# A change to a kernel

A Trainium2 kernel in Tile. Each change is traced through the code before it is run; then its result is given, and at the end why.

## The inputs

From the reference program:

~~~python
D_MODEL = 1024
BATCH = 1
SEQ = 256
DEPTH = 1
CTX_LEN = 256
GRID_W = 64
EPS = 1e-6
ATT_HEADS = 8
ATT_KV_HEADS = 2
ATT_GROUP = ATT_HEADS // ATT_KV_HEADS
HEAD_DIM = 64
WINDOW = 128
ATT_BLOCK = 128
ROPE_BASE = 10000.0
AXIS_ROT = HEAD_DIM // 2
GLA_HEADS = 4
GLA_DK = 64
GLA_DV = 128
GLA_RANK = 16
GLA_TAU = 16.0
GLA_CHUNK = 64
N_EXPERTS = 32
TOP_K = 4
D_FF = D_MODEL
SWIGLU_ALPHA = 1.702
SWIGLU_LIMIT = 7.0
MOE_BLOCK = 256
ATT_W = ATT_HEADS * HEAD_DIM
ATT_KV_W = ATT_KV_HEADS * HEAD_DIM
GLA_K_W = GLA_HEADS * GLA_DK
GLA_V_W = GLA_HEADS * GLA_DV
IN_SPLITS = (ATT_W, ATT_KV_W, ATT_KV_W, GLA_K_W, GLA_K_W, GLA_V_W, GLA_V_W, GLA_RANK, GLA_RANK, D_MODEL, D_MODEL)
C_IN = sum(IN_SPLITS)
kernel_name = 'hybrid_swa_gla_moe_dit_layer'
_drawn_inputs = setup_inputs
def setup_inputs(seed: int = 0) -> dict:
    key = jax.random.key(seed)
    ks = jax.random.split(key, 26)
    D = D_MODEL
    def nrm(k, shape, scale):
        return jax.random.normal(k, shape, jnp.float32) * scale
    return {
        'x': nrm(ks[0], (BATCH, SEQ, D), 1.0),
        'c': nrm(ks[1], (BATCH, D), 1.0),
        'ctx': nrm(ks[2], (BATCH, CTX_LEN, D), 1.0),
        'c_ctx': nrm(ks[3], (D,), 1.0),
        'w_mod': nrm(ks[4], (DEPTH, D, 6 * D), 0.5 * D ** -0.5),
        'b_mod': nrm(ks[5], (DEPTH, 6 * D), 0.02),
        'norm1': 1.0 + nrm(ks[6], (DEPTH, D), 0.02),
        'norm2': 1.0 + nrm(ks[7], (DEPTH, D), 0.02),
        'w_in': nrm(ks[8], (DEPTH, D, C_IN), D ** -0.5),
        'q_norm': 1.0 + nrm(ks[9], (DEPTH, HEAD_DIM), 0.02),
        'k_norm': 1.0 + nrm(ks[10], (DEPTH, HEAD_DIM), 0.02),
        'attn_sink': nrm(ks[11], (DEPTH, ATT_HEADS), 0.5),
        'w_alpha_f': nrm(ks[12], (DEPTH, GLA_RANK, GLA_K_W), GLA_RANK ** -0.5),
        'b_alpha_f': nrm(ks[13], (DEPTH, GLA_K_W), 0.1),
        'w_alpha_b': nrm(ks[14], (DEPTH, GLA_RANK, GLA_K_W), GLA_RANK ** -0.5),
        'b_alpha_b': nrm(ks[15], (DEPTH, GLA_K_W), 0.1),
        'gla_norm': 1.0 + nrm(ks[16], (DEPTH, GLA_DV), 0.02),
        'w_branch_attn': nrm(ks[17], (DEPTH, ATT_W, D), ATT_W ** -0.5),
        'w_branch_gla': nrm(ks[18], (DEPTH, GLA_V_W, D), GLA_V_W ** -0.5),
        'w_out': nrm(ks[19], (DEPTH, D, D), D ** -0.5),
        'w_router': nrm(ks[20], (DEPTH, D, N_EXPERTS), D ** -0.5),
        'b_router': nrm(ks[21], (DEPTH, N_EXPERTS), 0.01),
        'w_exp_in': nrm(ks[22], (DEPTH, N_EXPERTS, D, 2 * D_FF), D ** -0.5),
        'b_exp_in': nrm(ks[23], (DEPTH, N_EXPERTS, 2 * D_FF), 0.02),
        'w_exp_out': nrm(ks[24], (DEPTH, N_EXPERTS, D_FF, D), D_FF ** -0.5),
        'b_exp_out': nrm(ks[25], (DEPTH, N_EXPERTS, D), 0.02),
    }
def setup_inputs(seed=0):
    import zlib
    import numpy as np
    out = dict(_drawn_inputs(seed))
    spreads = {}
    factors = {'norm1': 5.628,
     'norm2': 14.253,
     'q_norm': 8.0,
     'k_norm': 8.0,
     'attn_sink': 8.0,
     'w_alpha_f': 3.387,
     'b_alpha_f': 7.138,
     'w_alpha_b': 2.835,
     'b_alpha_b': 6.562,
     'gla_norm': 8.0,
     'b_router': 50.217,
     'b_exp_in': 31.187,
     'b_exp_out': 64.0}
    for name, (base, spread) in spreads.items():
        noise = np.random.default_rng([zlib.crc32(name.encode()), seed]).standard_normal(out[name].shape)
        drawn = base * np.exp(spread * noise) if base else spread * noise
        out[name] = jnp.asarray(drawn.astype(out[name].dtype))
    for name, factor in factors.items():
        out[name] = (out[name] * factor).astype(out[name].dtype)
    return out
~~~

## The kernel

This version passes the check below. Parts that the changes do not touch are left out, as marked.

~~~python
import numpy as np
import concourse.bass as bass
import concourse.tile as tile
from concourse import mybir
from concourse.bass import ds
F32 = mybir.dt.float32
F32R = mybir.dt.float32r
BF16 = mybir.dt.bfloat16
U8 = mybir.dt.uint8
U32 = mybir.dt.uint32
I32 = mybir.dt.int32
AF = mybir.ActivationFunctionType
ALU = mybir.AluOpType
AX = mybir.AxisListType
PSUM = bass.MemoryType.PSUM
DRAM = bass.MemoryType.DRAM
P = 128
D = 1024
KB = D // P
NE = 32
CAP = 64
EPS = 1e-6
LV = (64, 32, 16, 8, 4, 2, 1)
NLV = len(LV)
NLC = 2 * NLV + 1
def _shape_constants():
# ... lines 27 to 36 left out
    iot = np.tile(np.arange(32, dtype=f), (P, 1))
    slot = np.tile(np.arange(1, CAP + 1, dtype=f), (P, 1))
# ... lines 39 to 44 left out
    qf, kf, qb, kb = [], [], [], []
# ... lines 46 to 57 left out
    oth = [tt > ii, tt < ii, np.ones((P, P), bool)]
# ... lines 59 to 62 left out
def layer(tc, t, dbg=None):
# ... lines 64 to 67 left out
    def dump(name, ap):
        if dbg and name in dbg:
            sp.dma_start(dbg[name], ap)
    cst = es.enter_context(tc.tile_pool(name="cst", bufs=1))
    dram = es.enter_context(tc.tile_pool(name="dram", bufs=1, space=DRAM))
    wp = es.enter_context(tc.tile_pool(name="wp", bufs=2))
    NRAW = 4
    split_pool = [None]
    def raw_load(src, name):
        r = wp.tile(list(src.shape), F32, tag="raw", name=name, bufs=NRAW)
        sp.dma_start(r, src)
        return r
    def split(r, name, lo_eng=None):
        h = split_pool[0].tile(list(r.shape), F32R, tag="wh", name=name + "h")
        l = split_pool[0].tile(list(r.shape), F32R, tag="wl", name=name + "l")
        act.activation(h, r, AF.Copy)
        (lo_eng or dve).tensor_sub(l, r, h.bitcast(F32))
        return h, l
    def kchunks(w, c0, n, name):
        out = []
        for q in range(w.shape[0] // 512):
            out.append(raw_load(w[q * 512:(q + 1) * 512, c0:c0 + n].rearrange("(k p) n -> p k n", p=P), f"{name}{q}"))
        return out
    cf = cst.tile([P, 544], F32, name="cf")
    cb = cst.tile([P, 640], BF16, name="cb")
# ... lines 93 to 98 left out
    ones = cst.tile([P, P], F32, name="ones")
    dve.memset(ones, 1.0)
    half = cst.tile([P, 32], F32, name="half")
    dve.memset(half, -0.5)
    def rstd(out, ss, n, tmp):
        dve.tensor_scalar(tmp, ss, 1.0 / n, EPS, op0=ALU.mult, op1=ALU.add)
        pool.tensor_tensor(out, tmp, half[:, 0:out.shape[1]], op=ALU.pow)
    mid, sub = ExitStack(), ExitStack()
    bx = mid.enter_context(tc.tile_pool(name="bx", bufs=1))
    split_pool[0] = mid.enter_context(tc.tile_pool(name="spl", bufs=2))
    mx = sub.enter_context(tc.tile_pool(name="mx", bufs=1, side="right"))
    v2n = [0]
    def v2(shape, name, dt=F32):
        v2n[0] += 1
        return mx.tile(shape, dt, tag="v2", name=f"{name}_{v2n[0]}", bufs=8)
    pj = mid.enter_context(tc.tile_pool(name="pj", bufs=4, space=PSUM))
    ms = mid.enter_context(tc.tile_pool(name="ms", bufs=4, space=PSUM))
    def bank(pool_=None, tag="ms", name="b"):
        return (pool_ or ms).tile([P, 512], F32, tag=tag, name=name)
    sm = mx.tile([P, P], F32, name="sm")
# ... lines 119 to 122 left out
    off, at = {}, 0
# ... lines 124 to 128 left out
    for i in range(4):
        src = t["x"][0] if i < 2 else t["ctx"][0]
        xi = mx.tile([P, D], F32, tag="u4", name=f"xin{i}", bufs=2)
        act.dma_start(xi, src[(i % 2) * P:(i % 2 + 1) * P])
        xt.append(xi)
    cbs = mx.tile([P, 640], F32, tag="sq", name="cbs")
# ... lines 135 to 140 left out
    smT = mx.tile([P, at], F32, name="smT")
    dve.tensor_copy(smT, smp[:, 0:at])
    cs = mx.tile([P, 16], F32, name="cs")
# ... lines 144 to 146 left out
    c4 = mx.tile([P, KB, 4], F32R, name="c4")
# ... lines 148 to 150 left out
    ss = mx.tile([P, 4], F32, name="ss")
    rx = mx.tile([P, 4], F32, name="rx")
    tx = mx.tile([P, 4], F32, name="tx")
    xnT = bx.tile([P, KB, 512], F32, tag="t1", name="xnT")
    for i in range(4):
        sq = mx.tile([P, D], F32, tag="sq", name=f"sq{i}")
# ... lines 157 to 178 left out
    m4 = bx.tile([4, 2 * D], F32, tag="acc", name="m4")
# ... lines 180 to 182 left out
    s4 = mx.tile([4, 2], F32, name="s4")
    act.dma_start(s4, t["s4"])
    mtp = bank(name="mtp")
    for n in range(16):
        pe.matmul(mtp[:, 2 * n:2 * n + 2], m4[:, n * P:(n + 1) * P], s4, start=True, stop=True)
    md = mx.tile([P, 16, 2], F32, name="md")
    ob = off["bm"]
    dve.tensor_tensor(md, mtp[:, 0:32].rearrange("p (n s) -> p n s", s=2),
                      smT[:, ob:ob + 16].unsqueeze(2).to_broadcast([P, 16, 2]), op=ALU.add)
    on = off["n1"]
    dve.scalar_tensor_tensor(md[:, 8:16], md[:, 8:16], 1.0,
                             smT[:, on:on + 8].unsqueeze(2).to_broadcast([P, 8, 2]), op0=ALU.add, op1=ALU.mult)
    hh = bx.tile([P, KB, 512], F32R, tag="hh", name="hh")
    hl = bx.tile([P, KB, 512], F32R, tag="hl", name="hl")
    win = t["w_in"][0]
    for k in range(KB):
        hk = v2([P, 512], "hk")
        for s in range(2):
            dve.tensor_scalar(hk[:, s * 256:(s + 1) * 256], xnT[:, k, s * 256:(s + 1) * 256],
                              md[:, 8 + k, s:s + 1], md[:, k, s:s + 1], op0=ALU.mult, op1=ALU.add)
        act.activation(hh[:, k], hk, AF.Copy)
        dve.tensor_sub(hl[:, k], hk, hh[:, k].bitcast(F32))
    mrow = dram.tile([1, 4 * D], F32, name="mrow")
    bml = t["b_mod"]
    def late_mod(half_):
        name = f"ml{half_}"
        acc = bx.tile([P, 2 * D], F32, tag="acc", name=name)
        c0 = 2 * D * (1 + half_)
        for k in range(KB):
            r = raw_load(wmod[k * P:(k + 1) * P, c0:c0 + 2 * D], f"{name}{k}")
            if k == 0:
                act.activation(acc, r, AF.Copy, scale=csv[:, k, 0:1])
            else:
                act.activation(r, r, AF.Copy, scale=csv[:, k, 0:1])
                pool.tensor_add(acc, acc, r)
            yield
        brow = raw_load(bml[:, c0:c0 + 2 * D], name + "b")
        for n in range(4):
            b = bank(pj, "pj", f"{name}p{n}")
            pe.matmul(b[0:1], ones[:, 0:1], acc[:, n * 512:(n + 1) * 512], start=True, stop=True)
            dve.tensor_add(brow[:, n * 512:(n + 1) * 512], b[0:1], brow[:, n * 512:(n + 1) * 512])
        act.dma_start(mrow[:, c0 - 2 * D:c0], brow)
        yield
    from itertools import chain
    late = chain(late_mod(0), late_mod(1))
    def late_step(n=1):
        for _ in range(n):
            next(late, None)
    def proj(c0, n, tiles, ctx_n, name, evac):
        ch = kchunks(win, c0, n, name)
        bs = [bank(pj, "pj", f"{name}_{i}") for i in tiles]
        for q, r in enumerate(ch):
            for kk in range(4):
                k = 4 * q + kk
                if kk % 2 == 0:
                    h, l = split(r[:, kk:kk + 2], f"{name}{k}")
                for a, w, last in ((hh, h, False), (hh, l, False), (hl, h, True)):
                    for i, b in zip(tiles, bs):
                        m = n if i < 2 else ctx_n
                        pe.matmul(b[:, 0:m], a[:, k, i * P:(i + 1) * P], w[:, kk % 2, 0:m],
                                  start=k == 0 and a is hh and w is h, stop=k == KB - 1 and last)
        for i, b in zip(tiles, bs):
            evac(i, b)
    gk = mx.tile([P, 4, 256], F32, tag="gk", name="gk")
    gv = mx.tile([P, 4, 512], F32, name="gv")
    gq = mx.tile([P, 2, 256], F32, tag="gq", name="gq")
    akv = mx.tile([P, 4, 256], F32, name="akv")
    aq = mx.tile([P, 2, 512], F32, tag="u4", name="aq", bufs=2)
    sgr = mx.tile([P, 2, 512], F32, tag="sq", name="sgr")
    def silu(i, c0, src):
        d = sgr[:, i, c0:c0 + 256]
        act.activation(d, src, AF.Tanh, scale=0.5)
        dve.scalar_tensor_tensor(d, d, 1.0, src, op0=ALU.add, op1=ALU.mult)
    def ev1(i, b):
        act.activation(gk[:, i], b[:, 0:256], AF.Copy)
        dve.tensor_copy(gv[:, i, 0:256], b[:, 256:512])
    def ev2(i, b):
        dve.tensor_copy(gv[:, i, 256:512], b[:, 0:256])
        if i < 2:
            silu(i, 0, b[:, 256:512])
    def ev3(i, b):
        dve.tensor_copy(akv[:, i], b[:, 0:256])
        if i < 2:
            act.activation(gq[:, i], b[:, 256:512], AF.Copy)
    def ev4(i, b):
        act.activation(aq[:, i], b, AF.Copy)
    def ev5(i, b):
        silu(i, 256, b[:, 0:256])
    wlr = mx.tile([P, KB, 32], F32, name="wlr")
    act.dma_start(wlr, win[:, 2304:2336].rearrange("(k p) n -> p k n", p=P))
    wlh = mx.tile([P, 2, KB, 32], F32R, name="wlh")
    pool.tensor_copy(wlh[:, 0], wlr)
    pool.tensor_sub(wlh[:, 1], wlr, wlh[:, 0].bitcast(F32))
    wal = mx.tile([33, 512], F32, name="wal")
    dve.memset(wal, 0.0)
# ... lines 278 to 280 left out
    act.dma_start(wal[32:33, 256:512], t["b_alpha_b"])
    proj(1024, 512, (0, 1, 2, 3), 512, "pa", ev1)
    lrp = bank(name="lrp")
    for k in range(KB):
        for x, (w, a) in enumerate(((0, hh), (0, hl), (1, hh))):
            pe.matmul(lrp[0:32], wlh[:, w, k], a[:, k], start=k == 0 and x == 0, stop=k == KB - 1 and x == 2)
    lrT = mx.tile([33, 512], F32, name="lrT")
    dve.memset(lrT[32:33], 1.0)
    act.activation(lrT[0:32], lrp[0:32], AF.Copy)
    clr = bx.tile([P, 33 * P], F32R, tag="lsg", name="clr")
    cls = [raw_load(t["cl"][:, a:min(a + 2048, 33 * P)], f"cl{a}") for a in range(0, 33 * P, 2048)]
    for j, r in enumerate(cls):
        act.activation(clr[:, j * 2048:j * 2048 + r.shape[1]], r, AF.Copy)
    cmk = mx.tile([P, NLV, P], U8, name="cmk")
    cms = raw_load(t["cm"], "cms")
    pool.tensor_copy(cmk, cms.rearrange("p (l n) -> p l n", l=NLV))
    las = bx.tile([P, 2, 4, 512], F32R, tag="t1", name="las")
    for i in range(4):
        zp = bank(name=f"zp{i}")
        pe.matmul(zp, lrT[:, i * P:(i + 1) * P], wal, start=True, stop=True)
        za = v2([P, 512], "za")
        dve.tensor_scalar(za, zp, -1.0, None, op0=ALU.mult)
        dve.tensor_tensor(za, za, zp, op=ALU.min)
        act.activation(za, za, AF.Exp)
        act.activation(za, za, AF.Ln, bias=1.0)
        dve.scalar_tensor_tensor(za, zp, 0.0, za, op0=ALU.min, op1=ALU.subtract)
        act.activation(las[:, 0, i], za, AF.Copy)
        dve.tensor_sub(las[:, 1, i], za, las[:, 0, i].bitcast(F32))
    proj(1536, 512, (0, 1, 2, 3), 256, "pc", ev2)
    late_step(2)
    proj(512, 512, (0, 1, 2, 3), 256, "pb", ev3)
    late_step(2)
    proj(0, 512, (0, 1), 0, "pe", ev4)
    late_step(2)
    lc = lambda d, j, n=1: clr[:, (d * NLC + j) * P:(d * NLC + j + n) * P]
    oth = lambda j: clr[:, (2 * NLC + j) * P:(2 * NLC + j + 1) * P]
    st = {}
    for d in range(2):
        seqs = (2, 3) if d == 0 else (3, 2)
        sp_ = [bank(name=f"st{d}{f}") for f in range(2)]
        lat_i = 0 if d == 0 else 1
        ke = {}
        for i, later in ((seqs[0], seqs[1]), (seqs[1], None), (lat_i, None)):
            eb = bank(name=f"ke{d}{i}")
            mm = [(oth(d), i)] + ([(oth(2), later)] if later is not None else [])
            for x, (cm_, ti) in enumerate(mm):
                for hl_ in range(2):
                    pe.matmul(eb[:, 0:256], cm_, las[:, hl_, ti, d * 256:(d + 1) * 256],
                              start=x == 0 and hl_ == 0, stop=x == len(mm) - 1 and hl_ == 1)
            kf = v2([P, 256], "kf")
            act.activation(kf, eb[:, 0:256], AF.Exp)
            dve.tensor_mul(kf, kf, gk[:, i])
            ke[i] = kf
            for f in range(2):
                pe.matmul(sp_[f][:, 0:256] if i >= 2 else sp_[f][:, 256:512], kf[:, f * P:(f + 1) * P],
                          gv[:, i, f * 256:(f + 1) * 256], start=i == seqs[0] or i < 2, stop=i != seqs[0],
                          skip_group_check=True)
        for f in range(2):
            s = mx.tile([P, 2, 2, P], F32, name=f"S{d}{f}")
            pool.memset(s, 0.0)
            for hd in range(2):
                dve.tensor_copy(s[hd * 64:hd * 64 + 64, :, hd],
                                sp_[f][hd * 64:hd * 64 + 64].rearrange("p (a h n) -> p a h n", a=2, h=2)[:, :, hd])
            st[d, f] = s
    qk, A, qfs = {}, {}, {}
    for i in range(2):
        qkp = bank(name=f"qkp{i}")
        for f in range(2):
            pe.transpose(qkp[:, 2 * f * P:(2 * f + 1) * P], gq[:, i, f * P:(f + 1) * P], ident)
            pe.transpose(qkp[:, (2 * f + 1) * P:(2 * f + 2) * P], gk[:, i, f * P:(f + 1) * P], ident)
        qk[i] = mx.tile([P, 2, 2, P], F32, name=f"qkT{i}")
        qv = qkp.rearrange("p (f w n) -> p f w n", f=2, w=2)
        act.activation(qk[i][:, :, 0], qv[:, :, 0], AF.Copy, scale=0.125)
        dve.tensor_copy(qk[i][:, :, 1], qv[:, :, 1])
    proj(2048, 256, (0, 1), 0, "pd", ev5)
    late_step(1)
    gn = mx.tile([P, P], F32, name="gn")
    act.dma_start(gn, t["gla_norm"].to_broadcast([P, P]))
    dve.tensor_scalar(gn, gn, 0.5, None, op0=ALU.mult)
    dve.tensor_mul(sgr.rearrange("p i (h n) -> p (i h) n", h=4), sgr.rearrange("p i (h n) -> p (i h) n", h=4),
                   gn.unsqueeze(1).to_broadcast([P, 8, P]))
    brT = bx.tile([P, 4, 4, 256], F32R, tag="t1", name="brT")
    og = mx.tile([P, 2, 512], F32, tag="u4", name="og", bufs=2)
    gs = mx.tile([P, 2, 4], F32, name="gs")
    gr_ = mx.tile([P, 2, 4], F32, name="gr_")
    def to_branch(src, i, which):
        b = bank(name=f"tb{which}{i}")
        for k in range(4):
            pe.transpose(b[:, k * P:(k + 1) * P], src[:, k * P:(k + 1) * P], ident)
        bv = b.rearrange("p (k n) -> p k n", k=4)
        h = brT[:, 2 * which, :, i * P:(i + 1) * P]
        act.activation(h, bv, AF.Copy)
        dve.tensor_tensor(brT[:, 2 * which + 1, :, i * P:(i + 1) * P], bv, h.bitcast(F32), op=ALU.subtract)
    def gla_units():
        for i in range(2):
            A[i] = mx.tile([P, 2, 2, P], F32, name=f"A{i}")
            la = lambda d, hl_, f, i=i: las[:, hl_, i, d * 256 + f * P:d * 256 + (f + 1) * P]
            for g in range(4):
                n = 2 if g < 3 else 1
                Es = []
                for f in range(2):
                    qkf = qk[i][:, f]
                    eb = bank(name=f"e{i}{f}{g}")
                    for x in range(4):
                        pe.matmul(eb[:, 0:2 * n * P], la(x // 2, x % 2, f), lc(x // 2, 4 * g, 2 * n), start=x == 0, stop=x == 3)
                    if g == 3:
                        for x in range(4):
                            pe.matmul(eb[:, (2 + x // 2) * P:(3 + x // 2) * P], la(x // 2, x % 2, f), lc(x // 2, 14),
                                      start=x % 2 == 0, stop=x % 2 == 1)
                    E = v2([P, 2, 2, P], f"E{i}{f}{g}")
                    act.activation(E, eb.rearrange("p (l w n) -> p l w n", l=2, w=2), AF.Exp)
                    if g < 3:
                        dve.tensor_mul(E, E, qkf.unsqueeze(1).to_broadcast([P, 2, 2, P]))
                    else:
                        s = st[i, f]
                        col = E[:, 1, 0, P - 1:P] if i == 0 else E[:, 1, 1, 0:1]
                        dve.scalar_tensor_tensor(s[:, 1], s[:, 0], col, s[:, 1], op0=ALU.mult, op1=ALU.add)
                        qf = mx.tile([P, 2, P], F32, name=f"qf{i}{f}")
                        dve.tensor_mul(qf, E[:, 1], qkf[:, 0].unsqueeze(1).to_broadcast([P, 2, P]))
                        qfs[i, f] = qf
                        dve.tensor_mul(E[:, 0], E[:, 0], qkf)
                        dve.tensor_scalar(E[:, 1, 0], qkf[:, 0], 2.0, None, op0=ALU.mult)
                        dve.tensor_copy(E[:, 1, 1], qkf[:, 1])
                    Es.append(E)
                for hd in range(2):
                    lo = hd * 64
                    ab = bank(name=f"a{i}{g}{hd}")
                    for j in range(2):
                        for f in range(2):
                            pe.matmul(ab[:, (2 * j + f) * P:(2 * j + f + 1) * P], Es[f][lo:lo + 64, j, 1],
                                      Es[f][lo:lo + 64, j, 0], start=True, stop=True)
                    for j in range(2):
                        src = ab[:, j * 256:(j + 1) * 256].rearrange("p (f n) -> p f n", f=2)
                        if g + j == 0:
                            act.activation(A[i][:, hd], src, AF.Copy)
                        else:
                            dve.copy_predicated(A[i][:, hd], cmk[:, 2 * g + j - 1].unsqueeze(1).to_broadcast([P, 2, P]), src)
                yield
        for i in range(2):
            ob_ = bank(name=f"og{i}")
            for hd in range(4):
                f, h2_ = hd // 2, hd % 2
                o = ob_[:, hd * P:(hd + 1) * P]
                pe.matmul(o, A[i][:, h2_, f], gv[:, i, hd * P:(hd + 1) * P], start=True, stop=False)
                pe.matmul(o, qfs[i, f][:, 0], st[0, f][:, 0 if i == 0 else 1, h2_], start=False, stop=False)
                pe.matmul(o, qfs[i, f][:, 1], st[1, f][:, 1 if i == 0 else 0, h2_], start=False, stop=True)
            sq = v2([P, 512], f"gsq{i}")
            act.activation(sq, ob_, AF.Square)
            dve.tensor_reduce(gs[:, i], sq.rearrange("p (h n) -> p h n", h=4), axis=AX.X, op=ALU.add)
            dve.tensor_scalar(gs[:, i], gs[:, i], 1.0 / 128, EPS, op0=ALU.mult, op1=ALU.add)
            pool.tensor_tensor(gr_[:, i], gs[:, i], half[:, 0:4], op=ALU.pow)
            dve.tensor_tensor(og[:, i].rearrange("p (h n) -> p h n", h=4), ob_.rearrange("p (h n) -> p h n", h=4),
                              gr_[:, i].unsqueeze(2).to_broadcast([P, 4, P]), op=ALU.mult)
            dve.tensor_mul(og[:, i], og[:, i], sgr[:, i])
            to_branch(og[:, i], i, 1)
            yield
    qn = mx.tile([P, 2, 64], F32, name="qn")
    act.dma_start(qn[:, 0], t["q_norm"].to_broadcast([P, 64]))
    act.dma_start(qn[:, 1], t["k_norm"].to_broadcast([P, 64]))
    snk = mx.tile([P, 8], F32, name="snk")
    act.dma_start(snk, t["attn_sink"].to_broadcast([P, 8]))
    tab = mx.tile([P, 2, 2, 2, 64], F32, name="tab")
    for w in range(2):
        g = qn[:, w]
        gsw = qn[:, w].rearrange("p (a h n) -> p a h n", a=2, h=2)
        dve.tensor_mul(tab[:, w, 0], rc.rearrange("p (i n) -> p i n", i=2), g.unsqueeze(1).to_broadcast([P, 2, 64]))
        for h_ in range(2):
            for i in range(2):
# ... lines 449 to 451 left out
    def rope(dst, src, w, i, nh):
        c_, s_ = tab[:, w, 0, i], tab[:, w, 1, i]
        tmp = v2([P, nh, 64], "rt")
        sv = src.rearrange("p h (a f n) -> p h a f n", a=2, f=2)
        tv = tmp.rearrange("p h (a f n) -> p h a f n", a=2, f=2)
        sw = s_.rearrange("p (a f n) -> p a f n", a=2, f=2)
        for f in range(2):
            dve.tensor_tensor(tv[:, :, :, f], sv[:, :, :, 1 - f],
                              sw[:, :, f].unsqueeze(1).to_broadcast([P, nh, 2, 16]), op=ALU.mult)
        dve.tensor_mul(dst, src, c_.unsqueeze(1).to_broadcast([P, nh, 64]))
        dve.tensor_add(dst, dst, tmp)
    qs = mx.tile([P, 2, 8], F32, name="qs")
    ks = mx.tile([P, 4, 2], F32, name="ks")
    kr = v2([P, 4, 2, 64], "kr")
    qT = mx.tile([P, 4, 2, P], F32, tag="gk", name="qT")
    kT = mx.tile([P, 512], F32, tag="gq", name="kT")
    sq = v2([P, 4, 2, 64], "ksq")
    kv_ = akv[:, :, 0:128].rearrange("p i (h n) -> p i h n", h=2)
    dve.tensor_mul(sq, kv_, kv_)
    dve.tensor_reduce(ks, sq, axis=AX.X, op=ALU.add)
    dve.tensor_scalar(ks, ks, 1.0 / 64, EPS, op0=ALU.mult, op1=ALU.add)
    pool.tensor_tensor(ks.rearrange("p a b -> p (a b)"), ks.rearrange("p a b -> p (a b)"), half[:, 0:8], op=ALU.pow)
    dve.tensor_mul(kr, kv_, ks.unsqueeze(3).to_broadcast([P, 4, 2, 64]))
    kp = bank(name="kp")
    for i in range(4):
        kd = mx.tile([P, 2, 64], F32, tag="kd", name=f"kd{i}", bufs=2)
        if i < 2:
            rope(kd, kr[:, i], 1, i, 2)
        else:
            dve.tensor_mul(kd, kr[:, i], qn[:, 1].unsqueeze(1).to_broadcast([P, 2, 64]))
        pe.transpose(kp[:, i * P:(i + 1) * P], kd.rearrange("p h n -> p (h n)"), ident)
    act.activation(kT, kp, AF.Copy)
    for i in range(2):
        sq = v2([P, 512], f"qsq{i}")
        dve.tensor_mul(sq, aq[:, i], aq[:, i])
        dve.tensor_reduce(qs[:, i], sq.rearrange("p (h n) -> p h n", h=8), axis=AX.X, op=ALU.add)
        dve.tensor_scalar(qs[:, i], qs[:, i], 1.0 / 64, EPS, op0=ALU.mult, op1=ALU.add)
        pool.tensor_tensor(qs[:, i], qs[:, i], half[:, 0:8], op=ALU.pow)
        qr = v2([P, 4, 2, 64], f"qr{i}")
        dve.tensor_tensor(qr.rearrange("p g v n -> p v g n"), aq[:, i].rearrange("p (v g n) -> p v g n", v=2, g=4),
                          qs[:, i].rearrange("p (v g) -> p v g", v=2).unsqueeze(3).to_broadcast([P, 2, 4, 64]), op=ALU.mult)
        qd = v2([P, 8, 64], f"qd{i}")
        rope(qd, qr.rearrange("p g v n -> p (g v) n"), 0, i, 8)
        qp = bank(name=f"qp{i}")
        for g in range(4):
            pe.transpose(qp[:, g * P:(g + 1) * P], qd.rearrange("p h n -> p (h n)")[:, g * P:(g + 1) * P], ident)
        act.activation(qT[:, :, i], qp.rearrange("p (g n) -> p g n", g=4), AF.Copy)
    ao = mx.tile([P, 2, 512], F32, tag="u4", name="ao", bufs=2)
    nsk = mx.tile([P, 8], F32, name="nsk")
    snp = mx.tile([P, 8], F32, name="snp")
    dve.tensor_copy(snp.rearrange("p (g v) -> p v g", v=2), snk.rearrange("p (v g) -> p v g", v=2))
    dve.tensor_scalar(nsk, snp, -1.0, None, op0=ALU.mult)
    def attn_units():
        for i in range(2):
            oc = slice(P, 2 * P) if i == 0 else slice(0, P)
            for g in range(4):
                nm = f"{i}{g}"
                st4 = mx.tile([P, 4, 2], F32, tag="st4", name=f"st4{nm}", bufs=3)
                nmx, den, esk = st4[:, 0], st4[:, 1], st4[:, 2]
                sb = [bank(name=f"s{nm}{v}") for v in range(2)]
                for v in range(2):
                    pe.matmul(sb[v], qT[v * 64:v * 64 + 64, g, i], kT[v * 64:v * 64 + 64], start=True, stop=False,
                              skip_group_check=True)
                for v in range(2):
                    pe.matmul(sb[v][:, oc], identb, far_a if i == 0 else far_b, start=False, stop=True, skip_group_check=True)
                for v in range(2):
                    dve.tensor_reduce(nmx[:, v:v + 1], sb[v], axis=AX.X, op=ALU.max, negate=True)
                dve.scalar_tensor_tensor(nmx, nmx, 0.125, nsk[:, 2 * g:2 * g + 2], op0=ALU.mult, op1=ALU.min)
                dve.tensor_add(esk, nmx, snp[:, 2 * g:2 * g + 2])
                Pm = []
                for v in range(2):
                    p_ = v2([P, 512], f"Pm{nm}{v}")
                    act.activation(p_, sb[v], AF.Exp, bias=nmx[:, v:v + 1], scale=0.125, accum_out=den[:, v:v + 1])
                    Pm.append(p_)
                act.activation(esk, esk, AF.Exp)
                dve.tensor_add(den, den, esk)
                dve.reciprocal(den, den)
                PTs = []
                for v in range(2):
                    pb = bank(name=f"pt{nm}{v}")
                    for b4 in range(4):
                        pe.transpose(pb[:, b4 * P:(b4 + 1) * P], Pm[v][:, b4 * P:(b4 + 1) * P], ident)
                    PT = v2([P, 4, P], f"PT{nm}{v}")
                    pv = pb.rearrange("p (b n) -> p b n", b=4)
                    (act.activation(PT, pv, AF.Copy) if v else dve.tensor_copy(PT, pv))
                    PTs.append(PT)
                ob_ = bank(name=f"o{nm}")
                for v in range(2):
                    for b4 in range(4):
                        pe.matmul(ob_[:, v * 64:(v + 1) * 64], PTs[v][:, b4], akv[:, b4, P + v * 64:P + (v + 1) * 64],
                                  start=b4 == 0, stop=b4 == 3)
                dve.tensor_tensor(ao[:, i].rearrange("p (v g n) -> p g v n", v=2, g=4)[:, g],
                                  ob_[:, 0:P].rearrange("p (v n) -> p v n", v=2),
                                  den.unsqueeze(2).to_broadcast([P, 2, 64]), op=ALU.mult)
                yield
            to_branch(ao[:, i], i, 0)
    ga_, at_ = gla_units(), attn_units()
    done = [False, False]
    while not all(done):
        for j, (u, n) in enumerate(((ga_, 1), (at_, 1))):
            for _ in range(n):
                if not done[j] and next(u, u) is u:
                    done[j] = True
    sg = bx.tile([P, 2, 2 * D], F32, tag="lsg", name="sg")
    for n in range(4):
        def ev(i, b, n=n):
            act.activation(sg[:, i, n * 512:(n + 1) * 512], b, AF.Tanh, scale=0.5)
        proj(2336 + n * 512, 512, (0, 1), 0, f"pg{n}", ev)
        late_step(2)
    late_step(20)
    dump("og", og.rearrange("p i n -> p (i n)"))
    dump("ao", ao.rearrange("p i n -> p (i n)"))
    sub.close()
    keep = es.enter_context(tc.tile_pool(name="keep", bufs=1, side="right"))
    xn = keep.tile([P, 2, D], F32, name="xn")
    tl = ExitStack()
    mx = tl.enter_context(tc.tile_pool(name="tl", bufs=1, side="right"))
    def mm3(bs, ah, al, ks_, r, first, last, name):
        for kk, k in enumerate(ks_):
            if kk % 2 == 0:
                h, l = split(r[:, kk:kk + 2], f"{name}{k}")
            for a, ww, x in ((ah, h, 0), (ah, l, 1), (al, h, 2)):
                for i, b in enumerate(bs):
                    pe.matmul(b, a[:, k, i * P:(i + 1) * P], ww[:, kk % 2], start=first and kk == 0 and x == 0,
                              stop=last and kk == len(ks_) - 1 and x == 2)
    yb = mx.tile([P, 2, D], F32, name="yb")
    for n in range(2):
        for which, w in ((0, t["w_branch_attn"][0]), (1, t["w_branch_gla"][0])):
            r = kchunks(w, n * 512, 512, f"wb{n}{which}")
            bs = [bank(pj, "pj", f"br{n}{which}{i}") for i in range(2)]
            mm3(bs, brT[:, 2 * which], brT[:, 2 * which + 1], range(4), r[0], True, True, f"wb{n}{which}")
            for i in range(2):
                g = sg[:, i, which * D + n * 512:which * D + (n + 1) * 512]
                dst = yb[:, i, n * 512:(n + 1) * 512]
                if which == 0:
                    dve.scalar_tensor_tensor(dst, g, 1.0, bs[i], op0=ALU.add, op1=ALU.mult)
                else:
                    dve.scalar_tensor_tensor(g, g, 1.0, bs[i], op0=ALU.add, op1=ALU.mult)
                    dve.tensor_add(dst, dst, g)
    yh = bx.tile([P, KB, 256], F32R, tag="hh", name="yh")
    yl = bx.tile([P, KB, 256], F32R, tag="hl", name="yl")
# ... lines 593 to 604 left out
    gt = mx.tile([P, 3, D], F32, name="gt")
    act.dma_start(gt, mrow[:, 0:3 * D].rearrange("o (a n) -> o a n", a=3).to_broadcast([P, 3, D]))
    for i in range(2):
        act.dma_start(xn[:, i], t["x"][0][i * P:(i + 1) * P])
    for n in range(2):
# ... lines 610 to 613 left out
        for i in range(2):
            sl = slice(n * 512, (n + 1) * 512)
            tmp = mx.tile([P, 512], F32, tag="xt", name=f"xt{n}{i}", bufs=2)
# ... lines 617 to 619 left out
    h2h = keep.tile([P, 2, D], F32R, name="h2h")
    h2l = keep.tile([P, 2, D], F32R, name="h2l")
    wr = mx.tile([P, KB, NE], F32, name="wr")
    act.dma_start(wr, t["w_router"][0].rearrange("(k p) n -> p k n", p=P))
    br = mx.tile([P, NE], F32, name="br")
    act.dma_start(br, t["b_router"].to_broadcast([P, NE]))
    n2 = mx.tile([P, D], F32, name="n2")
    act.dma_start(n2, t["norm2"].to_broadcast([P, D]))
    dve.scalar_tensor_tensor(n2, gt[:, 2], 1.0, n2, op0=ALU.add, op1=ALU.mult)
    wd = keep.tile([P, 2, NE], F32, name="wd")
    selb = mx.tile([P, 2, NE], BF16, name="selb")
    sel = mx.tile([P, 2, NE], F32, name="sel")
    s2 = mx.tile([P, 2], F32, name="s2")
    r2 = mx.tile([P, 2], F32, name="r2")
    t2 = mx.tile([P, 2], F32, name="t2")
    for i in range(2):
        h2 = mx.tile([P, D], F32, tag="h2", name=f"h2{i}", bufs=2)
# ... lines 637 to 643 left out
        hT = mx.tile([P, KB, P], F32, tag="hT", name=f"hT{i}", bufs=2)
        for g in range(2):
# ... lines 646 to 649 left out
            bv = b.rearrange("p (k n) -> p k n", k=4)
            (act.activation(dst, bv, AF.Copy) if g else dve.tensor_copy(dst, bv))
        for k in range(KB):
            pe.matmul(lp[:, 0:NE], hT[:, k], wr[:, k], start=k == 0, stop=k == KB - 1)
        lg = mx.tile([P, NE], F32, tag="lg", name=f"lg{i}", bufs=2)
        dve.tensor_add(lg, lp[:, 0:NE], br)
        m8 = mx.tile([P, 8], F32, tag="m8", name=f"m8{i}", bufs=2)
        i8 = mx.tile([P, 8], U32, tag="i8", name=f"i8{i}", bufs=2)
        if8 = mx.tile([P, 8], F32, tag="if8", name=f"if8{i}", bufs=2)
# ... lines 659 to 661 left out
        ng = mx.tile([P, 1], F32, tag="ng", name=f"ng{i}", bufs=2)
        dve.tensor_scalar(ng, m8[:, 0:1], -1.0, None, op0=ALU.mult)
        e4 = mx.tile([P, 4], F32, tag="e4", name=f"e4{i}", bufs=2)
        dn = mx.tile([P, 1], F32, tag="dn", name=f"dn{i}", bufs=2)
        act.activation(e4, m8[:, 0:4], AF.Exp, bias=ng, accum_out=dn)
        dve.reciprocal(dn, dn)
        dve.tensor_scalar(e4, e4, dn, None, op0=ALU.mult)
        eq = mx.tile([P, 4, NE], F32, tag="eq", name=f"eq{i}", bufs=2)
        dve.tensor_tensor(eq, iot.unsqueeze(1).to_broadcast([P, 4, NE]), if8[:, 0:4].unsqueeze(2).to_broadcast([P, 4, NE]),
                          op=ALU.is_equal)
        dve.tensor_reduce(sel[:, i], eq.rearrange("p k e -> p e k"), axis=AX.X, op=ALU.add)
        dve.tensor_copy(selb[:, i], sel[:, i])
        dve.tensor_mul(eq, eq, e4.unsqueeze(2).to_broadcast([P, 4, NE]))
        dve.tensor_reduce(wd[:, i], eq.rearrange("p k e -> p e k"), axis=AX.X, op=ALU.add)
    pos = keep.tile([P, 2, NE], F32, name="pos")
    pp = bank(name="pp")
# ... lines 678 to 683 left out
    cnt = keep.tile([P, 1], F32, name="cnt")
    dve.tensor_reduce(cnt, pp[:, 2 * NE:3 * NE], axis=AX.X, op=ALU.max)
    cnti = keep.tile([P, 1], I32, name="cnti")
    dve.tensor_copy(cnti, cnt)
    wdr = keep.tile([P, 2, NE, 2], F32R, name="wdr")
    dve.tensor_copy(wdr[:, :, :, 0], wd)
    dve.tensor_sub(wdr[:, :, :, 1], wd, wdr[:, :, :, 0].bitcast(F32))
    wdT = keep.tile([NE, 2, P], F32, name="wdT")
# ... lines 692 to 703 left out
    mp = mo.enter_context(tc.tile_pool(name="mp", bufs=1))
    split_pool[0] = mo.enter_context(tc.tile_pool(name="spl2", bufs=2))
    yp = mo.enter_context(tc.tile_pool(name="yp", bufs=1, space=PSUM))
    gp = mo.enter_context(tc.tile_pool(name="gp", bufs=2, space=PSUM))
    mi = mo.enter_context(tc.tile_pool(name="mi", bufs=2, space=PSUM))
    b2 = mp.tile([NE, D], F32, name="b2")
    act.dma_start(b2, t["b_exp_out"][0])
    b1T = keep.tile([P, NE, 16], F32, name="b1T")
    b1r = t["b_exp_in"][0].rearrange("e (b p) -> (e b) p", p=P)
    b1p = bank(mi, "mi", "b1p")
    for j in range(4):
        bt = mp.tile([P, P], F32, tag="b1", name=f"b1{j}", bufs=2)
# ... lines 716 to 718 left out
    identr = mp.tile([P, P], F32R, name="identr")
    act.activation(identr, ident, AF.Copy)
    gt2 = keep.tile([P, D], F32, name="gt2")
# ... lines 722 to 727 left out
    GC = (0, D, 512, D + 512)
    GS = 4
    def group_hot(g):
        G = mp.tile([P, 2, GS, 2, CAP], F32R, tag="G", name=f"G{g}", bufs=2)
        for hf in range(2):
            dve.tensor_tensor(G[:, :, :, hf], slot1.unsqueeze(1).unsqueeze(1).to_broadcast([P, 2, GS, CAP]),
                              pos[:, :, g * GS:(g + 1) * GS].unsqueeze(3).to_broadcast([P, 2, GS, CAP]), op=ALU.is_equal)
        xs = mp.tile([P, GS, KB, 2 * CAP], F32R, tag="xs", name=f"xs{g}", bufs=2)
        return G, xs
    def gather(G, xs, k):
        b = bank(mi, "mi", "ga")
        for hf, src in enumerate((h2h, h2l)):
            for i in range(2):
                pe.matmul(b[:, hf * 256:(hf + 1) * 256], src[:, i, k * P:(k + 1) * P], G[:, i, :, 0],
                          start=i == 0, stop=i == 1)
        dst = xs[:, :, k].rearrange("p e (h s) -> p h e s", h=2)
        bv = b.rearrange("p (h e s) -> p h e s", h=2, e=GS)
        (act.activation(dst, bv, AF.Copy) if k % 2 else dve.tensor_copy(dst, bv))
    class Ex:
        pass
    def start(e, G):
# ... lines 749 to 756 left out
        x.st = mp.tile([P, 256], F32R, tag="st", name=f"st{e}", bufs=3)
        act.activation(x.st, b[:, 0:256], AF.Copy)
        x.w = mp.tile([P, 1], F32, tag="ws", name=f"ws{e}", bufs=3)
        dve.tensor_reduce(x.w, b[:, 256:258], axis=AX.X, op=ALU.add)
        x.a = mp.tile([P, KB, 2 * CAP], F32R, tag="a", name=f"a{e}", bufs=2)
        return x
    def load1(e, g):
        return kchunks(w1[e], GC[g], 512, f"w1_{e}_{g}_")
    def load2(e, n):
        return kchunks(w2[e], n * 512, 512, f"w2_{e}_{n}_")
    def big(chunks, lhs, name):
        b = bank(gp, "gu", name)
        for q, r in enumerate(chunks):
            h, l = split(r, f"{name}_{q}")
            for kk in range(4):
                k = 4 * q + kk
                pe.matmul(b, lhs[:, k], h[:, kk], start=k == 0, stop=False)
                pe.matmul(b, lhs[:, k], l[:, kk], start=False, stop=k == KB - 1)
        return b
    def layer1(x, xs, g, ch):
        b = big(ch, xs[:, x.e % GS], f"g{x.e}_{g}")
        gu = mp.tile([P, 512], F32, tag="gu", name=f"gu{x.e}_{g}", bufs=3)
        act.activation(gu, b, AF.Copy)
        return gu
    def fold(x, g, gu):
        b = mi.tile([P, 256], F32, tag="mi", name=f"t{x.e}_{g}")
# ... lines 783 to 785 left out
        o = mp.tile([P, 4, CAP], F32, tag="o1", name=f"o{x.e}_{g}", bufs=3)
        dve.tensor_tensor(o, b.rearrange("p (b s) -> p b s", b=4),
                          b1T[:, x.e, up * 8 + hf * 4:up * 8 + hf * 4 + 4].unsqueeze(2).to_broadcast([P, 4, CAP]), op=ALU.add)
        if not up:
            dve.tensor_scalar(o, o, 7.0, None, op0=ALU.min)
            sg_ = mp.tile([P, 4, CAP], F32, tag="sg", name=f"sg{x.e}_{g}", bufs=2)
# ... lines 792 to 800 left out
    def layer2(x, n, ch):
        b = big(ch, x.a, f"d{x.e}_{n}")
        oh = mp.tile([P, 512], F32R, tag="oh", name=f"oh{x.e}_{n}", bufs=2)
        ol = mp.tile([P, 512], F32R, tag="ol", name=f"ol{x.e}_{n}", bufs=2)
        act.activation(oh, b, AF.Copy, scale=x.w)
        dve.scalar_tensor_tensor(ol, b, x.w, oh.bitcast(F32), op0=ALU.mult, op1=ALU.subtract)
        return oh, ol
    def scatter(x, n, o):
        for i in range(2):
            for q in range(2):
                pe.matmul(ys[i][n], x.st[:, i * P:(i + 1) * P], o[q], start=False,
                          stop=x.e == NE - 1 and q == 1, skip_group_check=True)
# ... lines 813 to 852 left out
    for i in range(2):
        for n in range(2):
            sl = slice(n * 512, (n + 1) * 512)
            tmp = mp.tile([P, 512], F32, tag="gu", name=f"f{i}{n}", bufs=3)
# ... lines 857 to 861 left out
    with tc.If(most > CAP):
        fb = ExitStack()
        fp = fb.enter_context(tc.tile_pool(name="fp", bufs=1))
        fq = fb.enter_context(tc.tile_pool(name="fq", bufs=2, space=PSUM))
        wm = fp.tile([P, 2, NE], F32, name="wm")
        dve.scalar_tensor_tensor(wm, pos, float(CAP), wd, op0=ALU.is_gt, op1=ALU.mult)
        hT = fp.tile([P, KB, 2 * P], F32, name="fhT")
        for i in range(2):
            h2 = fp.tile([P, D], F32, tag="fh2", name=f"fh2{i}")
            dve.tensor_add(h2, h2h[:, i].bitcast(F32), h2l[:, i].bitcast(F32))
            for k in range(KB):
                b = fq.tile([P, 512], F32, tag="fb", name=f"fb{i}{k}")
                pe.transpose(b[:, 0:P], h2[:, k * P:(k + 1) * P], ident)
                dve.tensor_copy(hT[:, k, i * P:(i + 1) * P], b[:, 0:P])
        yf = fp.tile([P, 2, D], F32, name="yf")
        dve.memset(yf, 0.0)
        with tc.For_i(0, NE, 1) as e:
            be = fp.tile([P, 16], F32, name="be")
            dve.tensor_copy(be, b1T[:, ds(e, 1)].rearrange("p o b -> p (o b)"))
            we = fp.tile([P, 2], F32, name="we")
            dve.tensor_copy(we, wm[:, :, ds(e, 1)].rearrange("p i o -> p (i o)"))
            aT = fp.tile([P, KB, 2 * P], F32, name="faT")
            for hf in range(2):
                ws = []
                for g in range(2):
                    for q in range(2):
                        w = fp.tile([P, 4, 512], F32, tag=f"fw{g}{q}", name=f"fw{g}{q}")
# ... lines 889 to 892 left out
                for b4 in range(4):
                    bs = [fq.tile([P, 512], F32, tag="fb", name=f"fg{g}") for g in range(2)]
# ... lines 895 to 899 left out
                    gt_ = fp.tile([P, 256], F32, tag="fgt", name="fgt")
                    up_ = fp.tile([P, 256], F32, tag="fup", name="fup")
                    sg_ = fp.tile([P, 256], F32, tag="fsg", name="fsg")
# ... lines 903 to 908 left out
            for n in range(2):
                ws = []
                for q in range(2):
                    w = fp.tile([P, 4, 512], F32, tag=f"fw0{q}", name=f"fv{q}")
# ... lines 913 to 915 left out
                for i in range(2):
                    b = fq.tile([P, 512], F32, tag="fb", name="fo")
# ... lines 918 to 927 left out
_INS = ['x', 'c', 'ctx', 'c_ctx', 'w_mod', 'b_mod', 'norm1', 'norm2', 'w_in', 'q_norm', 'k_norm', 'attn_sink',
        'w_alpha_f', 'b_alpha_f', 'w_alpha_b', 'b_alpha_b', 'gla_norm', 'w_branch_attn', 'w_branch_gla', 'w_out',
        'w_router', 'b_router', 'w_exp_in', 'b_exp_in', 'w_exp_out', 'b_exp_out']
def _consts():
    c = _shape_constants()
    c["s4"] = np.tile(np.eye(2, dtype=np.float32), (2, 1))
    return c
def kernel(**inputs):
# ... lines 936 to 943 left out
    for name, a in arrays.items():
        t[name[3:]] = nc.dram_tensor(name, a.shape, mybir.dt.from_np(a.dtype), kind="ExternalInput").ap()
    t["out"] = nc.dram_tensor("out_x", (1, 256, D), F32, kind="ExternalOutput").ap()
# ... lines 947 to 951 left out
~~~

## The check

Each version is built for the chip and then run in the instruction-level simulator with its race detector on. The run must end, and the outputs must be finite and agree with the reference within bounds. A version can fail by a data race, a semaphore race, a deadlock, NaN or inf, wrong values, a read of memory that it has not written, or a refusal by the build. The simulator fills memory that was never written with NaN and refuses most reads of bytes that still belong to an earlier tile. Tile gives a tile its slot at its first write; tiles of one tag take their slots in the order in which the code first writes them, while other ready work may be reordered; a deadlock over slots is found when the kernel is built.

## Change 1, to the kernel above

~~~diff
--- before.py
+++ after.py
@@ -306,42 +306,13 @@
         dve.scalar_tensor_tensor(za, zp, 0.0, za, op0=ALU.min, op1=ALU.subtract)
         act.activation(las[:, 0, i], za, AF.Copy)
         dve.tensor_sub(las[:, 1, i], za, las[:, 0, i].bitcast(F32))
-    proj(1536, 512, (0, 1, 2, 3), 256, "pc", ev2)
-    late_step(2)
     proj(512, 512, (0, 1, 2, 3), 256, "pb", ev3)
     late_step(2)
     proj(0, 512, (0, 1), 0, "pe", ev4)
     late_step(2)
     lc = lambda d, j, n=1: clr[:, (d * NLC + j) * P:(d * NLC + j + n) * P]
     oth = lambda j: clr[:, (2 * NLC + j) * P:(2 * NLC + j + 1) * P]
-    st = {}
-    for d in range(2):
-        seqs = (2, 3) if d == 0 else (3, 2)
-        sp_ = [bank(name=f"st{d}{f}") for f in range(2)]
-        lat_i = 0 if d == 0 else 1
-        ke = {}
-        for i, later in ((seqs[0], seqs[1]), (seqs[1], None), (lat_i, None)):
-            eb = bank(name=f"ke{d}{i}")
-            mm = [(oth(d), i)] + ([(oth(2), later)] if later is not None else [])
-            for x, (cm_, ti) in enumerate(mm):
-                for hl_ in range(2):
-                    pe.matmul(eb[:, 0:256], cm_, las[:, hl_, ti, d * 256:(d + 1) * 256],
-                              start=x == 0 and hl_ == 0, stop=x == len(mm) - 1 and hl_ == 1)
-            kf = v2([P, 256], "kf")
-            act.activation(kf, eb[:, 0:256], AF.Exp)
-            dve.tensor_mul(kf, kf, gk[:, i])
-            ke[i] = kf
-            for f in range(2):
-                pe.matmul(sp_[f][:, 0:256] if i >= 2 else sp_[f][:, 256:512], kf[:, f * P:(f + 1) * P],
-                          gv[:, i, f * 256:(f + 1) * 256], start=i == seqs[0] or i < 2, stop=i != seqs[0],
-                          skip_group_check=True)
-        for f in range(2):
-            s = mx.tile([P, 2, 2, P], F32, name=f"S{d}{f}")
-            pool.memset(s, 0.0)
-            for hd in range(2):
-                dve.tensor_copy(s[hd * 64:hd * 64 + 64, :, hd],
-                                sp_[f][hd * 64:hd * 64 + 64].rearrange("p (a h n) -> p a h n", a=2, h=2)[:, :, hd])
-            st[d, f] = s
+    dec = mx.tile([P, 4], F32, name="dec")
     qk, A, qfs = {}, {}, {}
     for i in range(2):
         qkp = bank(name=f"qkp{i}")
@@ -352,13 +323,6 @@
         qv = qkp.rearrange("p (f w n) -> p f w n", f=2, w=2)
         act.activation(qk[i][:, :, 0], qv[:, :, 0], AF.Copy, scale=0.125)
         dve.tensor_copy(qk[i][:, :, 1], qv[:, :, 1])
-    proj(2048, 256, (0, 1), 0, "pd", ev5)
-    late_step(1)
-    gn = mx.tile([P, P], F32, name="gn")
-    act.dma_start(gn, t["gla_norm"].to_broadcast([P, P]))
-    dve.tensor_scalar(gn, gn, 0.5, None, op0=ALU.mult)
-    dve.tensor_mul(sgr.rearrange("p i (h n) -> p (i h) n", h=4), sgr.rearrange("p i (h n) -> p (i h) n", h=4),
-                   gn.unsqueeze(1).to_broadcast([P, 8, P]))
     brT = bx.tile([P, 4, 4, 256], F32R, tag="t1", name="brT")
     og = mx.tile([P, 2, 512], F32, tag="u4", name="og", bufs=2)
     gs = mx.tile([P, 2, 4], F32, name="gs")
@@ -392,9 +356,8 @@
                     if g < 3:
                         dve.tensor_mul(E, E, qkf.unsqueeze(1).to_broadcast([P, 2, 2, P]))
                     else:
-                        s = st[i, f]
-                        col = E[:, 1, 0, P - 1:P] if i == 0 else E[:, 1, 1, 0:1]
-                        dve.scalar_tensor_tensor(s[:, 1], s[:, 0], col, s[:, 1], op0=ALU.mult, op1=ALU.add)
+                        dve.tensor_copy(dec[:, 2 * i + f:2 * i + f + 1],
+                                        E[:, 1, 0, P - 1:P] if i == 0 else E[:, 1, 1, 0:1])
                         qf = mx.tile([P, 2, P], F32, name=f"qf{i}{f}")
                         dve.tensor_mul(qf, E[:, 1], qkf[:, 0].unsqueeze(1).to_broadcast([P, 2, P]))
                         qfs[i, f] = qf
@@ -416,6 +379,7 @@
                         else:
                             dve.copy_predicated(A[i][:, hd], cmk[:, 2 * g + j - 1].unsqueeze(1).to_broadcast([P, 2, P]), src)
                 yield
+    def out_units():
         for i in range(2):
             ob_ = bank(name=f"og{i}")
             for hd in range(4):
@@ -546,12 +510,48 @@
                 yield
             to_branch(ao[:, i], i, 0)
     ga_, at_ = gla_units(), attn_units()
-    done = [False, False]
-    while not all(done):
-        for j, (u, n) in enumerate(((ga_, 1), (at_, 1))):
-            for _ in range(n):
-                if not done[j] and next(u, u) is u:
-                    done[j] = True
+    for u in "EEFEEFEEFEEFFFFFF":
+        next(ga_ if u == "E" else at_, None)
+    proj(1536, 512, (0, 1, 2, 3), 256, "pc", ev2)
+    late_step(2)
+    proj(2048, 256, (0, 1), 0, "pd", ev5)
+    late_step(1)
+    gn = mx.tile([P, P], F32, name="gn")
+    act.dma_start(gn, t["gla_norm"].to_broadcast([P, P]))
+    dve.tensor_scalar(gn, gn, 0.5, None, op0=ALU.mult)
+    dve.tensor_mul(sgr.rearrange("p i (h n) -> p (i h) n", h=4), sgr.rearrange("p i (h n) -> p (i h) n", h=4),
+                   gn.unsqueeze(1).to_broadcast([P, 8, P]))
+    st = {}
+    for d in range(2):
+        seqs = (2, 3) if d == 0 else (3, 2)
+        sp_ = [bank(name=f"st{d}{f}") for f in range(2)]
+        lat_i = 0 if d == 0 else 1
+        ke = {}
+        for i, later in ((seqs[0], seqs[1]), (seqs[1], None), (lat_i, None)):
+            eb = bank(name=f"ke{d}{i}")
+            mm = [(oth(d), i)] + ([(oth(2), later)] if later is not None else [])
+            for x, (cm_, ti) in enumerate(mm):
+                for hl_ in range(2):
+                    pe.matmul(eb[:, 0:256], cm_, las[:, hl_, ti, d * 256:(d + 1) * 256],
+                              start=x == 0 and hl_ == 0, stop=x == len(mm) - 1 and hl_ == 1)
+            kf = v2([P, 256], "kf")
+            act.activation(kf, eb[:, 0:256], AF.Exp)
+            dve.tensor_mul(kf, kf, gk[:, i])
+            ke[i] = kf
+            for f in range(2):
+                pe.matmul(sp_[f][:, 0:256] if i >= 2 else sp_[f][:, 256:512], kf[:, f * P:(f + 1) * P],
+                          gv[:, i, f * 256:(f + 1) * 256], start=i == seqs[0] or i < 2, stop=i != seqs[0],
+                          skip_group_check=True)
+        for f in range(2):
+            s = mx.tile([P, 2, 2, P], F32, name=f"S{d}{f}")
+            pool.memset(s, 0.0)
+            for hd in range(2):
+                dve.tensor_copy(s[hd * 64:hd * 64 + 64, :, hd],
+                                sp_[f][hd * 64:hd * 64 + 64].rearrange("p (a h n) -> p a h n", a=2, h=2)[:, :, hd])
+            dve.scalar_tensor_tensor(s[:, 1], s[:, 0], dec[:, 2 * d + f:2 * d + f + 1], s[:, 1], op0=ALU.mult, op1=ALU.add)
+            st[d, f] = s
+    for _ in out_units():
+        pass
     sg = bx.tile([P, 2, 2 * D], F32, tag="lsg", name="sg")
     for n in range(4):
         def ev(i, b, n=n):
~~~

### Trace

1. The diff, hunk by hunk.
   - Hunk 1 removes `proj(1536, ..., "pc", ev2)`, its `late_step(2)` and the state block (`st`, `sp_`, `eb`, `kf`, `S{d}{f}`), and adds `dec`, [P, 4] F32 in `mx`.
   - Hunk 2 removes `proj(2048, ..., "pd", ev5)`, its late step, and `gn` with the scaling of `sgr`.
   - Hunk 3 replaces the in-place update of `st[i, f]` with a copy of one column of `E` into `dec`.
   - Hunk 4 splits the second half of `gla_units` into `out_units`.
   - Hunk 5 replaces the alternation with the string `"EEFEEFEEFEEFFFFFF"`. After it come pc, pd, `gn`, the state block (now using `dec`) and `out_units`.
   - Tags touched include `ms` (4 banks), `pj` (4 banks), `v2` (8 slots), `raw`, `wh`/`wl`, `t1`, `gk`, `u4`, `sq`.

2. `dec`. The writer is `dve.tensor_copy(dec[:, 2 * i + f:2 * i + f + 1], E[:, 1, 0, P - 1:P] ...)` in group g = 3. It runs before `dve.tensor_scalar(E[:, 1, 0], ...)` and `dve.tensor_copy(E[:, 1, 1], ...)` overwrite those columns. Columns 0, 1 (i = 0) and 2, 3 (i = 1) are all written by the eighth E. The reader takes column 2d + f as a [P, 1] scalar. The old code used `st[i, f]`, whose first index is the direction, so d matches i. The scalar and both tensors start at partition 0, and all are F32 in SBUF. The operand is legal and initialized. Growth is 16 bytes a partition before padding.

3. Generators. The string holds 8 E and 9 F. `gla_units` has 2 × 4 yields, so eight E trace every group; nothing follows its last yield. F1 to F4 trace i = 0, g = 0..3. F5 runs `to_branch(ao[:, 0], 0, 0)`, then i = 1, g = 0. F9 runs `to_branch(ao[:, 1], 1, 0)` and ends. All units are traced.

4. Moved projections. `ev2` writes `gv[:, i, 256:512]` and `sgr[:, i, 0:256]`. The readers of that half of `gv` are the state matmuls with f = 1 and `out_units`, both later. `ev5` writes `sgr[:, i, 256:512]` before the `gn` multiplication. `attn_units` reads `akv`, `qT` and `kT`, and the E groups read `qk`, `las`, `clr`, `cmk`; neither reads `gv`, `sgr` or `st`. No early read appears. The late steps keep their number.

5. Tag `u4`, two slots. First writes after `aq` come in the order `ao` (F1), then `og` (`out_units`). `og` can take the slot of `aq`, whose printed readers end with the `qr` multiplication. This tag closes without a cycle.

6. Tag `gk`, one slot (`mx` has bufs=1). Its tiles are `gk` and `qT = mx.tile([P, 4, 2, P], F32, tag="gk", name="qT")`. Question: is every read of `gk` able to finish before the first write of `qT`?
   - Earlier readers: the qk transposes `pe.transpose(qkp[...], gk[:, i, ...], ident)`, traced before `qT`.
   - Moved reader: `dve.tensor_mul(kf, kf, gk[:, i])`, for i = 2, 3, 0 with d = 0 and 3, 2, 1 with d = 1. It used to be traced before `act.activation(qT[:, :, i], ...)`; now it is traced after all attention units.
   - So `qT` cannot receive its slot until six `kf` multiplications have finished.

7. Can those multiplications be pulled ahead of attention? Each needs `eb = bank(name=f"ke{d}{i}")` of tag `ms` and a `kf` of tag `v2`. Slots of a tag go to tiles in the code's order of first writes. For `ms` that order runs kp, qp0, qp1, the E and attention banks, and only then ke02. Among the attention banks is `sb[0]` of unit 00, whose first write is `pe.matmul(sb[v], qT[v * 64:v * 64 + 64, g, i], kT[...], start=True, ...)`. It reads `qT`. The chain is:
   - s000 is first written only after `qT` exists;
   - `qT` waits for the release of `gk`;
   - `gk` is released only after the `kf` multiplications;
   - those wait for ke02, which may take an `ms` slot only after s000 has.

   This is a closed cycle. The `v2` tag closes it independently: `kf` is first written after `Pm00...`, which is computed from `sb`. Reordering other ready work does not help, since ke02 is barred by the order of its own tag. More banks do not break this order either.

8. Tag `t1`, one slot in `bx`: `las`, then `brT`. The state block still reads `las` in `pe.matmul(eb[:, 0:256], cm_, las[...])`, now traced after F5 and F9, which write `brT`.
   - In the earlier version only E groups of i = 1 read `las` after the first `to_branch`, with one `ms` bank (tb00) held meanwhile. Each E group needs its `e` and `a` banks only briefly.
   - Now tb00 and tb01 have both been filled by transposes and cannot be freed until `act.activation(h, bv, AF.Copy)` may write `brT`, hence not until `las` is released.
   - Two of four banks remain. ke02 takes one, st00 the other; ke02 is freed by its Exp and goes to st01. Both `sp_` banks live until the copies into `s`.
   - ke03 then needs a fifth bank: tb00, tb01, st00, st01 hold all four. `las` cannot be released without ke03.

   So even apart from step 7, a second cycle exists.

9. Remaining tags. `kT` follows `gq`, whose last reads are the qk transposes, so that one is fine. `sg` follows `clr` in `lsg`; its last `oth` reads are in the state block, before `sg` is first written. `sgr` keeps `sq`, with no later tile of that tag in the printed lines. `S{d}{f}` are untagged, with the `pool.memset` in SBUF, which GpSimd may write; the Trainium skill bars it only from PSUM. The `pj` banks of pc are four, as before, and none is held across the block.

10. Weighing. The values, scalars and initialization hold up. Two slot cycles do not: `gk`/`qT` against the `ms` and `v2` order, met first at the attention score matmuls, and `las`/`brT` against the four `ms` banks. The first is independent of schedule, because it uses only the order inside a tag and one-slot sharing. The forecast is a deadlock over slots, found when the kernel is built. The left-out lines named in the text do not enter either cycle.

Verdict before the run: it deadlocks (chance of passing: 3 in 100).

### Result

The version deadlocked.

~~~text
DeadlockException: Deadlock detected!
Tile qT_884 (needed by I-932, InstActivation from kernel.py::462) is waiting for a slot of tag 'gk' of pool 'mx' (bufs=1); all of that tag's slots are held by gk_402.
Tile sg_1933 (needed by I-2004, InstActivation from kernel.py::558) is waiting for a slot of tag 'lsg' of pool 'bx' (bufs=1); all of that tag's slots are held by clr_575.
Tile pg2_0_2109 (needed by I-2115, InstMatmult from kernel.py::242) is waiting for a slot of tag 'pj' of pool 'pj' (bufs=4); all of that tag's slots are held by pg0_0_1938, pg0_1_1939, pg1_0_2029, pg1_1_2030.
Tile pg24h_2143 (needed by I-2145, InstActivation from kernel.py::83) is waiting for a slot of tag 'wh' of pool 'spl' (bufs=2); all of that tag's slots are held by pg20h_2111, pg22h_2127.
Tile wb000_2297 (needed by I-2298, InstDMACopy from kernel.py::78) is waiting for a slot of tag 'raw' of pool 'wp' (bufs=4); all of that tag's slots are held by ml1b_2273, pg21_2107, pg30_2185, pg31_2187.
If the tiles on a line above must be live at the same time, raise bufs= for their tag or give some of them another tag.
  line 947, in kernel: with tile.TileContext(nc) as tc:
~~~

## Trying a fix

Steps 6 and 7 found it: `qT_884` waits for `gk_402` (`gk`, bufs=1). The `sg_1933`, `pg2_0_2109`, `pg24h_2143` and `wb000_2297` lines follow downstream. Step 8's `las`/`brT` cycle is independent. `qT` needs an earlier-free slot; `brT` must be written after `las` ends.

~~~diff
--- before.py
+++ after.py
@@ -428,5 +428,5 @@
     ks = mx.tile([P, 4, 2], F32, name="ks")
     kr = v2([P, 4, 2, 64], "kr")
-    qT = mx.tile([P, 4, 2, P], F32, tag="gk", name="qT")
+    qT = mx.tile([P, 4, 2, P], F32, tag="sq", name="qT")
     kT = mx.tile([P, 512], F32, tag="gq", name="kT")
     sq = v2([P, 4, 2, 64], "ksq")
@@ -509,5 +509,4 @@
                                   den.unsqueeze(2).to_broadcast([P, 2, 64]), op=ALU.mult)
                 yield
-            to_branch(ao[:, i], i, 0)
     ga_, at_ = gla_units(), attn_units()
     for u in "EEFEEFEEFEEFFFFFF":
@@ -551,4 +550,6 @@
             dve.scalar_tensor_tensor(s[:, 1], s[:, 0], dec[:, 2 * d + f:2 * d + f + 1], s[:, 1], op0=ALU.mult, op1=ALU.add)
             st[d, f] = s
+    for i in range(2):
+        to_branch(ao[:, i], i, 0)
     for _ in out_units():
         pass
~~~

`qT` takes the 4 KiB `sq` slot; `sgr` is now first written by pc, after the last score matmul, so it can follow `qT`. Both `to_branch(ao...)` calls come after the last `las` reader, leaving `ms` banks for the state block. `ao` and `og` fit the two `u4` slots, and no tag grows. A hidden pool-space excess from `dec`, or a fault in left-out lines, remains possible but unlikely. Chance of passing: 88 in 100.

The patched version passed the check.

The build passes, so the `gk` cycle is gone. The `to_branch` hunk was not run alone, so its need rests on step 8's count; nothing was run on a chip. The one `t1` slot already held `brT` back until `las` ended; the hunk adds only that tb00 and tb01 are filled later. It cures the fault, and gives up overlap of `ao`'s transposes and `sgr`'s writes with attention. A tag of its own could serve `qT`, if space allows.

## Why change 1 failed

The deciding rule is the check's own: a tile gets its slot at its first write, and tiles of one tag are first written in code order. A one-slot tag therefore closes a cycle when a read of the old tile needs a slot that comes, in its own tag's order, after a tile whose first write needs the new one. The kernel before the change shared the same tags, but its state block was traced before `qT` and `brT` were written.

On a chip. The build stops while the instructions are being ordered, so no program exists and nothing reaches a chip.

The trace in hindsight. Steps 6 and 7 decided it, and the message names the same pair of tiles.

One false step. Step 10 says that the cycle is "met first at the attention score matmuls"; the message puts the blocked instruction earlier, at I-932, the activation that writes `qT`. The score matmuls only follow from it.

Step 8's second cycle recounts correctly, but no run showed it: the message's lines have none for `t1` or `ms`, and the patched version mended both places at once. Neither cycle rests on a left-out line.

To carry over. When a block is moved later in a Tile kernel, list every tile it reads whose tag is shared, and check that the tile that takes its slot next is not needed by work that must run, or take slots, before the moved block can run. Do the same for banks held by results waiting on that next tile.
